# A change to a kernel

A Trainium2 kernel in raw Bass. Each change is traced through the code before it is run; then its result is given, and at the end why.

## The inputs

From the reference program:

~~~python
D_MODEL = 1024
BATCH = 1
SEQ = 512
DEPTH = 2
GRID_W = 64
CTX_LEN = 256
POOL_W = 256
POOL_WINDOWS = (2, 4, 8, 16)
POOL_GROUP = POOL_W // len(POOL_WINDOWS)
CONV_W = 256
CONV_K = 31
DIFF_W = 256
DIFF_HEADS = 4
DIFF_DH = DIFF_W // (2 * DIFF_HEADS)
NA_W = 256
NA_HEADS = 4
NA_DH = NA_W // NA_HEADS
NA_ROWS = 8
NA_COLS = 16
D_MIX = POOL_W + CONV_W + DIFF_W + NA_W
D_FF = 2816
N_MOD = 9
ROPE_BASE = 10000.0
EPS = 1e-6
LN_EPS = 1e-5
Q_BLOCK = 128
NEG_INF = -1e30
OFF_POOL = 0
OFF_CONV = OFF_POOL + POOL_W
OFF_DIFF = OFF_CONV + 2 * CONV_W
OFF_NA = OFF_DIFF + 3 * DIFF_W
D_IN = OFF_NA + 3 * NA_W
kernel_name = "hybrid_parallel_mixer_dit_block"
_drawn_inputs = setup_inputs
def setup_inputs(seed: int = 0) -> dict:
    key = jax.random.key(seed)
    ks = jax.random.split(key, 23)
    nrm = lambda k, shape, s: jax.random.normal(k, shape, jnp.float32) * s
    L, D = DEPTH, D_MODEL
    return {
        'x': nrm(ks[0], (BATCH, SEQ, D), 1.0),
        'c': nrm(ks[1], (BATCH, D), 1.0),
        'ctx': nrm(ks[2], (BATCH, CTX_LEN, D), 1.0),
        'c_ctx': nrm(ks[3], (D,), 1.0),
        'w_mod': nrm(ks[4], (L, D, N_MOD * D), 0.5 * D ** -0.5),
        'b_mod': nrm(ks[5], (L, N_MOD * D), 0.02),
        'g_norm': 1.0 + nrm(ks[6], (L, 3, D), 0.1),
        'ffn_in': nrm(ks[7], (L, 2, D, 2 * D_FF), D ** -0.5),
        'ffn_out': nrm(ks[8], (L, 2, D_FF, D), D_FF ** -0.5),
        'w_in': nrm(ks[9], (L, D, D_IN), D ** -0.5),
        'w_out': nrm(ks[10], (L, D_MIX, D), D_MIX ** -0.5),
        'pool_w': nrm(ks[11], (L, len(POOL_WINDOWS), POOL_GROUP, POOL_GROUP), POOL_GROUP ** -0.5),
        'pool_scale': 1.0 + nrm(ks[12], (L, POOL_W), 0.1),
        'conv_dw': nrm(ks[13], (L, CONV_K, CONV_W), CONV_K ** -0.5),
        'conv_dw_b': nrm(ks[14], (L, CONV_W), 0.02),
        'conv_ln_g': 1.0 + nrm(ks[15], (L, CONV_W), 0.1),
        'conv_ln_b': nrm(ks[16], (L, CONV_W), 0.02),
        'conv_pw': nrm(ks[17], (L, CONV_W, CONV_W), CONV_W ** -0.5),
        'conv_pw_b': nrm(ks[18], (L, CONV_W), 0.02),
        'diff_lambda': nrm(ks[19], (L, 4, DIFF_DH), 0.1),
        'diff_subln_g': 1.0 + nrm(ks[20], (L, 2 * DIFF_DH), 0.1),
        'na_rpb': nrm(ks[21], (L, NA_HEADS, 2 * NA_ROWS - 1, 2 * NA_COLS - 1), 0.1),
        'g_final': 1.0 + nrm(ks[22], (D,), 0.1),
    }
def setup_inputs(seed=0):
    import zlib
    import numpy as np
    out = dict(_drawn_inputs(seed))
    spreads = {}
    factors = {'pool_scale': 2.944,
     'conv_dw_b': 8.0,
     'conv_ln_g': 3.703,
     'conv_ln_b': 23.158,
     'conv_pw_b': 8.0,
     'diff_lambda': 5.851,
     'diff_subln_g': 3.66,
     'na_rpb': 45.157}
    for name, (base, spread) in spreads.items():
        noise = np.random.default_rng([zlib.crc32(name.encode()), seed]).standard_normal(out[name].shape)
        drawn = base * np.exp(spread * noise) if base else spread * noise
        out[name] = jnp.asarray(drawn.astype(out[name].dtype))
    for name, factor in factors.items():
        out[name] = (out[name] * factor).astype(out[name].dtype)
    return out
~~~

## The kernel

This version passes the check below. Parts that the changes do not touch are left out, as marked.

~~~python
import math
import numpy as np
import concourse.bass as bass
from concourse import mybir
F32 = mybir.dt.float32
F32R = mybir.dt.float32r
ALU = mybir.AluOpType
ACT = mybir.ActivationFunctionType
AX_X = mybir.AxisListType.X
P = 128
D = 1024
LAYERS = 2
LAT = 512
CTX = 256
TOK = LAT + CTX
DC = D // P
# ... lines 17 to 19 left out
N_MOD = 9
# ... lines 21 to 30 left out
DH = 64
DIFF_DH = 32
# ... lines 33 to 59 left out
        self.name, self.layer, self.half, self.group = name, layer, half, group
        self.pairs, self.kc, self.tokens, self.first = pairs, kc, tokens, first
        self.next_kc = 0
        self.after_norm = name == "mix_in" or name == "up" and group == 0
def plan_phases():
    out, unit = [], 0
    def add(name, layer, half, group, pairs, kc, tokens):
# ... lines 67 to 72 left out
    for layer in range(LAYERS):
        last = layer == LAYERS - 1
        for half in range(2):
# ... lines 76 to 154 left out
class Tally:
    def __init__(self, engine, sems):
        self.engine, self.sems, self.n = engine, sems, {}
    def wait(self, name, more=1):
        self.n[name] = self.n.get(name, 0) + more
        self.engine.wait_ge(self.sems[name], self.n[name])
    def skip(self, name, more=1):
        self.n[name] = self.n.get(name, 0) + more
# ... lines 163 to 165 left out
def trunk(nc, xT, cond, w_mod, b_mod, gains, g_final, w_up, w_down, w_in, w_out, pool_w, conv_pw,
          conv_vec, conv_taps, lam_in, subln, rpb, consts, rope, pool_inv, masks, out):
    sems = {name: nc.alloc_semaphore(name) for name in SEMAPHORES}
    cursor = [((nc.sbuf_base + 31) // 32) * 32]
    def place(name, shape, dtype=F32, at=None):
        size = 4 * int(np.prod(shape[1:]))
        at = (at + 31) // 32 * 32 if at is not None else None
        if at is None:
            at = cursor[0]
            cursor[0] = at + (size + 31) // 32 * 32
        return nc.alloc_sbuf_tensor_at(name, shape, dtype, offset=at)
# ... lines 177 to 189 left out
    mod_vec = place("mod_vec", [P, 2, LAYERS * N_MOD * DC])
# ... lines 191 to 195 left out
    scale1 = place("scale1", [P, 2, DC])
    gates = place("gates", [P, 2, DC])
    eps_t = place("eps_t", [P, 2])
# ... lines 199 to 209 left out
    nmax = place("nmax", [P, 4])
    esum = place("esum", [P, 4])
# ... lines 212 to 217 stand in the diff
    sq = [place(f"sq{s}", [P, TOK]) for s in range(2)]
# ... lines 219 to 224 stand in the diff
    pool_sb = place("pool_sb", [P, WC, P], at=at_ssq + 4 * WC * W)
    at_y = cursor[0]
    y_hi = place("y_hi", [P, DC, TOK], F32R)
    y_lo = place("y_lo", [P, DC, TOK], F32R)
# ... lines 229 to 235 left out
    first_rows = [place(f"first_rows{i}", [P, 2 * MOD_COLS], at=at_y + c * 4 * TOK) for i, c in enumerate((DC - 1, 2 * DC - 1))]
# ... lines 237 to 265 left out
    roots = [turn[:, 0:LAT // 4], turn[:, LAT // 4:LAT // 2]]
    spread = [turn[:, LAT:2 * LAT], turn[:, LAT // 2:LAT]]
# ... lines 268 to 275 left out
    def halves(tokens):
        return ((0, LAT, 0), (LAT, TOK, 1)) if tokens == TOK else ((0, LAT // 2, 0), (LAT // 2, LAT, 0))
# ... lines 278 to 295 left out
    def mod_chunk(layer, i):
        return (layer * N_MOD + i) * DC
# ... lines 298 to 313 left out
    with nc.Block() as block:
        @block.sync
        def _(sp):
# ... lines 317 to 328 left out
            def stack_heads(layer):
                scored = scores_before(layer)
                per_head = diff_scores(layer) // HEADS
                for h in range(HEADS):
# ... lines 333 to 343 left out
                    for s in range(2):
                        c = h // 2
                        rows = slice(DIFF_DH * ((2 * h + s) % 4), DIFF_DH * ((2 * h + s) % 4) + DIFF_DH)
# ... lines 347 to 388 left out
        def _(pool):
# ... lines 390 to 412 left out
            def mixer(layer, mods_before):
# ... lines 414 to 422 left out
                pool.wait_ge(sems["y_lo"], y_count(layer, 1))
# ... lines 424 to 426 left out
                def step(instruction):
# ... lines 428 to 431 left out
                for c, inv in enumerate((act_buf, hid_buf)):
# ... lines 433 to 440 left out
                    if c == 0:
                        step(pool.tensor_tensor(pool_a[DH:P, 1:n - 1], pool_b[DH:P, 0:n - 2], pool_b[DH:P, 2:n], ALU.add))
                        halves = (pool_b, pool_a)
                    else:
# ... lines 445 to 447 left out
                        halves = (pool_b, pool_a)
                    for g, buf in enumerate(halves):
                        rows = slice(DH * g, DH * g + DH)
# ... lines 451 to 461 left out
                def mask_band(h, row):
# ... lines 463 to 465 left out
                    pool.tensor_tensor(bands[h][:, :, :], bands[h][:, :, :], m,
                                       (ALU.mult, ALU.add)[row]).then_inc(sems[("band_step", "band_ready")[row]], 1)
# ... lines 468 to 473 left out
                def qk_low(n_split, c):
                    pool.wait_ge(sems["qk_hi"], 4 * layer + n_split + 1)
                    w = TOK if c >= WC or layer < LAYERS - 1 else LAT
                    pool.tensor_tensor(qk_lo[:, c, 0:w], z[:, DIFF_Q + c, 0:w], qk_hi[c][:, 0:w].bitcast(F32),
                                       ALU.subtract).then_inc(sems["qk_lo"], 1)
                pool.wait_ge(sems["rope_done"], layer + 1)
                load_band(HEADS - 1)
                for k, (kind, h, tiles, ctx, last) in enumerate(attention_steps(layer < LAYERS - 1)):
# ... lines 482 to 494 left out
                    pool.tensor_tensor(e_sb[:, e, keys], e_sb[:, e, keys], factor, ALU.mult).then_inc(sems["half_scaled"], 1)
            def normalize(tokens):
                a, b, _ = halves(tokens)[1]
                norms[0] += 1
# ... lines 499 to 505 stand in the diff
            pool.wait_ge(sems[f"mod_first{MOD_FIRST - 1}"], 16)
            fetch_mod(MOD_FIRST, wait=False)
            fetched = MOD_FIRST + 1
            for n_phase, (p, (b0, n)) in enumerate(zip(PHASES, MOD_PLAN)):
# ... lines 510 to 524 left out
        def _(act):
            t = Tally(act, sems)
            def split_hi(p, i, s, ahead):
                kc = ahead
                if not kc:
# ... lines 530 to 532 left out
                act.activation(w_hi[s][:, 0:kc, :], raw[s][:, 0:kc, :], ACT.Copy).then_inc(sems["split_hi"], 1)
            def square(src, s, tokens, wait_buffer):
                if wait_buffer is not None:
                    act.wait_ge(sems["sum_squares"], wait_buffer)
                act.activation(sq[s][:, 0:tokens], src, ACT.Square).then_inc(sems["square"], 1)
            def root(tokens, half):
# ... lines 539 to 545 stand in the diff
                act.activation(rstd[:, a:b], spread[1][:, 0:b - a], ACT.Copy).then_inc(sems["rstd_copied"], 1)
# ... lines 547 to 567 stand in the diff
            def first_copy(j):
                t.wait("first_sum")
                if j >= 2:
                    act.wait_ge(sems["first_turn"], j - 1)
# ... lines 572 to 593 stand in the diff
            t.wait("const_rows", 3)
            t.wait("cond_silu")
            act.wait_ge(sems["first_pad"], 14)
            act.activation(cact_pad[:, :, 0:2], cact[:, :, :].rearrange("p t k -> p k t"), ACT.Copy).then_inc(sems["first_pad"], 1)
# ... lines 598 to 600 left out
            ssq_made[0] += DC - 1
            for s in range(2):
# ... lines 603 to 609 stand in the diff
            t.wait("inputs", 16 * 9)
            def up(p, mods):
                n = p.tokens
                h0 = hidden[0]
                pair0 = p.first // 2
                def body(i, ahead):
                    act.wait_ge(sems["unit_done"], 2 * i + (p.first + 1))
                    act.activation(like_unit(act_buf[:, 0:n], n, is_flat(p, i)), of_unit(0, n, is_flat(p, i)), ACT.Silu).then_inc(sems["slot_free0"], 1)
                    split_hi(p, i, 0, ahead)
                    split_hi(p, i, 1, ahead)
                    act.wait_ge(sems["slot_free1"], i + (pair0 + 1))
                    act.activation(h_hi[:, i, 0:n], hid_buf[:, 0:n], ACT.Copy).then_inc(sems["hidden_hi"], 1)
                act.wait_ge(sems["y_lo"], y_made[0])
                for a, b, _ in segments(p, mods):
# ... lines 624 to 629 left out
            def down(p, mods, squares):
                n = p.tokens
                pair0 = p.first // 2
                s0 = ssq_made[0]
                def body(i, ahead):
                    for s in range(2):
                        split_hi(p, i, s, ahead)
                        if squares:
                            act.wait_ge(sems[slot_free[s]], i + (pair0 + 1))
                            start = isinstance(i, int) and i == 0
                            square(x[:, 2 * i + s, 0:n], s, n, None if start else 2 * i + (s0 + s - 1))
                for a, b, _ in segments(p, mods):
# ... lines 642 to 645 left out
                    else:
                        with loop(act, a, b) as i:
                            body(i, p.kc)
            def down_last(p, norm):
                i, s0 = p.pairs - 1, ssq_made[0]
                (a0, b0, _), (a1, b1, _) = halves(p.tokens)
                for s in range(2):
                    t.wait("updated")
                    act.wait_ge(sems["sum_squares"], s0 + 2 * i + s - 1)
                    act.activation(sq[s][:, a0:b0], x[:, 2 * i + s, a0:b0], ACT.Square).then_inc(sems["square"], 1)
                root(p.tokens, 0)
                def second_square(s):
                    act.wait_ge(sems[slot_free[s]], p.first // 2 + i + 1)
                    act.activation(sq[s][:, a1:b1], x[:, 2 * i + s, a1:b1], ACT.Square).then_inc(sems["square"], 1)
                split_hi(p, i, 0, p.next_kc)
# ... lines 661 to 667 stand in the diff
                    if m < 2:
                        second_square(m)
# ... lines 670 to 678 stand in the diff
            def mix_in(p):
                def body(i, tokens, func, ahead):
# ... lines 681 to 685 left out
                for a, b, tokens in z_segments(p.layer):
                    func = ACT.Sigmoid if a == CONV_G // 2 else ACT.Copy
                    if b - a == 1:
                        body(a, tokens, func, p.kc if b < p.pairs else p.next_kc)
                    else:
                        with loop(act, a, b) as i:
                            body(i, tokens, func, p.kc)
            def mixer(layer):
# ... lines 694 to 697 left out
                def copy_values(k):
                    act.wait_ge(sems["v_turned"], layer * (TOK // P) + k + 1)
                    act.activation(v_sb[:, k, :], turn[:, 0:512], ACT.Copy).then_inc(sems["v_ready0"], 1)
                def qk_hi_part(c):
                    w = TOK if c >= WC else n
                    act.activation(qk_hi[c][:, 0:w], z[:, DIFF_Q + c, 0:w], ACT.Copy).then_inc(sems["qk_hi"], 1)
                def conv_squares():
                    act.wait_ge(sems["pool_d"], WC * (layer + 1))
                    for c in range(WC):
                        t.wait("conv_cent")
                        act.activation((act_buf, hid_buf)[c][:, 0:n], sq[c][:, 0:n], ACT.Square).then_inc(sems["conv_sq"], 1)
                def conv_root_and_pool():
                    t.wait("conv_var")
                    act.activation(rquad[:, 0:n // 4], outs[:, 0:n // 4], ACT.Sqrt, bias=eps_t[:, 1:2], scale=1.0 / W).then_inc(sems["conv_sqrt"], 1)
                    for c in range(WC):
                        t.wait("pool_mm")
                        act.activation(z[:, POOL_U + c, 0:n], (turn, outs)[c][:, 0:n], ACT.Identity,
                                       scale=cvecs[:, layer, 4, c:c + 1]).then_inc(sems["pool_out"], 1)
                def conv_silu():
                    for c in range(WC):
                        t.wait("conv_norm")
                        act.activation(sq[c][:, 0:n], sq[c][:, 0:n], ACT.Silu, bias=cvecs[:, layer, 2, c:c + 1],
                                       scale=cvecs[:, layer, 1, c:c + 1]).then_inc(sems["conv_act"], 1)
                def conv_bias(c):
                    t.wait("conv_pw")
                    act.activation(z[:, 2 * c, 0:n], outs[:, 0:n], ACT.Identity,
                                   bias=cvecs[:, layer, 3, c:c + 1]).then_inc(sems["conv_out"], 1)
# ... lines 725 to 739 left out
                def exponentials(k, s):
                    kind, h, tiles, ctx, _ = steps[k]
# ... lines 742 to 816 left out
                    act.activation(y_hi[:, m, 0:n], mixed[m][:, 0:n], ACT.Copy).then_inc(sems["y_hi"], 1)
# ... lines 818 to 832 left out
        def _(dve):
            t = Tally(dve, sems)
            y_made, ssq_made, squares_made, hidden = [0], [0], [0], [0]
            def split_lo(p, i, s, ahead):
                kc = ahead
# ... lines 838 to 840 left out
                dve.tensor_tensor(w_lo[s][:, 0:kc, :], raw[s][:, 0:kc, :], w_hi[s][:, 0:kc, :].bitcast(F32),
                                  ALU.subtract).then_inc(sems["split_lo"], 1)
# ... lines 843 to 858 left out
            def mod_quarters(b):
                dve.wait_ge(sems["mod_turned"], b - (MOD_FIRST - 1))
                dve.tensor_reduce(mod_quads[:, :], mod_turn[:, :, :].rearrange("p t (n q) -> p (t n) q", q=QUAD), AX_X,
                                  ALU.add).then_inc(sems["mod_quads"], 1)
            def mod_finish(b):
                dve.wait_ge(sems["mod_sum"], b - (MOD_FIRST - 1))
                dve.tensor_tensor(mod_diag[:, :, :], mod_ps.rearrange("p (n a) -> p n a", a=P // QUAD),
                                  quad_of[:, :].rearrange("p (n a) -> p n a", n=1).to_broadcast([P, 4, P // QUAD]),
                                  ALU.mult).then_inc(sems["mod_diagonal"], 1)
                dve.wait_ge(sems["mod_diagonal"], 2 * b - (2 * MOD_FIRST - 1))
                dve.tensor_reduce(mod_out[:, :], mod_diag[:, :, :], AX_X, ALU.add).then_inc(sems["mod_diagonal"], 1)
                dve.wait_ge(sems["mod_diagonal"], 2 * b - (2 * MOD_FIRST - 2))
                dve.tensor_tensor(mod_vec[:, :, bass.ds(2 * b, 2)], mod_out[:, :].rearrange("p (t c) -> p t c", t=2),
                                  mod_bias[:, :, bass.ds(2 * b, 2)].to_broadcast([P, 2, 2]),
                                  ALU.add).then_inc(sems["mod_vec"], 1)
            def add_squares(m_first, s, tokens, made):
                if m_first:
                    dve.tensor_copy(ssq[:, 0:tokens], sq[s][:, 0:tokens]).then_inc(sems["sum_squares"], 1)
                else:
                    dve.wait_ge(sems["sum_squares"], made)
                    dve.tensor_tensor(ssq[:, 0:tokens], ssq[:, 0:tokens], sq[s][:, 0:tokens], ALU.add).then_inc(sems["sum_squares"], 1)
            def invert_root(tokens, half):
# ... lines 881 to 887 stand in the diff
                mods_ready(layer, 3 * norm + 1)
                a = mod_chunk(layer, 3 * norm + 1)
                for tok in range(2):
# ... lines 891 to 917 stand in the diff
            def up(p, b0, mods):
                n = p.tokens
                pair0 = p.first // 2
                h0 = hidden[0]
                def body(i, ahead, with_mod):
# ... lines 923 to 928 left out
                    dve.wait_ge(sems["slot_free0"], i + (pair0 + 1))
                    if h0 or not isinstance(i, int) or i:
                        dve.wait_ge(sems["hidden_lo"], i + h0)
                    else:
                        dve.wait_ge(sems["y_lo"], y_made[0])
                    flat = is_flat(p, i)
                    dve.tensor_tensor(like_unit(hid_buf[:, 0:n], n, flat), like_unit(act_buf[:, 0:n], n, flat), of_unit(1, n, flat),
                                      ALU.mult).then_inc(sems["slot_free1"], 1)
                    split_lo(p, i, 1, ahead)
                    dve.wait_ge(sems["hidden_hi"], i + (h0 + 1))
                    dve.tensor_tensor(h_lo[:, i, 0:n], hid_buf[:, 0:n], h_hi[:, i, 0:n].bitcast(F32), ALU.subtract).then_inc(sems["hidden_lo"], 1)
# ... lines 940 to 948 left out
            def down(p, b0, mods, squares, gate):
# ... lines 950 to 953 left out
                if p.group == 0:
                    dve.tensor_scalar(gates[:, :, :], mod_vec[:, :, a:a + DC], 1.0 if p.name == "mix_out" else 0.5, None,
                                      ALU.mult).then_inc(sems["gates_ready"], 1)
# ... lines 957 to 983 left out
            def final_half(half):
                a, b, _ = halves(LAT)[half]
# ... lines 986 to 989 left out
            def down_last(p, b0, mods, norm):
# ... lines 991 to 1002 left out
                def add_square(half):
                    lo, hi, _ = parts[half]
                    dve.wait_ge(sems["square"], q0 + 2 * i + 1 + 2 * half)
                    dve.wait_ge(sems["sum_squares"], s0 + 2 * i + half)
                    dve.tensor_tensor(ssq[:, lo:hi], ssq[:, lo:hi], sq[0][:, lo:hi], ALU.add).then_inc(sems["sum_squares"], 1)
# ... lines 1008 to 1021 left out
                if norm is None:
# ... lines 1023 to 1027 left out
                def after(m):
                    if m == 0:
                        second_update(0)
                        split_lo(p, i, 0, p.next_kc)
                    if m == 1:
                        second_update(1)
                    if m == 2:
# ... lines 1035 to 1043 stand in the diff
                taps = [0]
                with_ctx = layer < LAYERS - 1
                conv_out = CONV_OUT if with_ctx else LAT
                def convolve(n):
                    for _ in range(n):
# ... lines 1049 to 1053 left out
                        if k == 0:
                            ins = dve.tensor_scalar(conv_acc[c][:, 0:conv_out], src, w, cvecs[:, layer, 0, c:c + 1], ALU.mult, ALU.add)
# ... lines 1056 to 1060 left out
                def rope(chunk, table):
                    half = DIFF_DH // 4
                    part = z[:, chunk, 0:LAT]
                    dve.stream_shuffle(sq[0][:, 0:LAT], part, [d ^ half for d in range(DIFF_DH)]).then_inc(sems["rope_step"], 1)
                    dve.tensor_tensor(sq[1][:, 0:LAT], part, rope_t[:, table, :], ALU.mult).then_inc(sems["rope_step"], 1)
                    t.wait("rope_step", 2)
                    dve.tensor_tensor(sq[0][:, 0:LAT], sq[0][:, 0:LAT], rope_t[:, table + 1, :], ALU.mult).then_inc(sems["rope_step"], 1)
                    t.wait("rope_step")
                    dve.tensor_tensor(part, sq[1][:, 0:LAT], sq[0][:, 0:LAT], ALU.add).then_inc(sems["rope_step"], 1)
# ... lines 1070 to 1074 left out
                for u in range(Z_UNITS):
                    split_lo(p, u // 2, u % 2, p.kc if u < Z_UNITS - 2 else p.next_kc)
                    if u == 3:
                        copied(2)
                        copied(3)
                        for c in range(WC):
                            for kind, (a, b) in kinds(TOK if with_ctx else LAT):
                                at = a + HALO * (kind + 1)
                                dve.tensor_tensor(conv_u[:, c, at:at + b - a], z[:, CONV_A + c, a:b],
                                                  z[:, CONV_G + c, a:b], ALU.mult).then_inc(sems["conv_u"], 1)
# ... lines 1085 to 1113 left out
            def mixer(layer):
# ... lines 1115 to 1142 left out
                spread = value_jobs(with_ctx)[-2][-1]
                def maxima(k, s):
                    kind, h, tiles, ctx, _ = steps[k]
# ... lines 1146 to 1164 left out
                def scale_probs(k):
                    kind, h, tiles, ctx, _ = steps[k]
# ... lines 1167 to 1208 left out
                for m in MIX_ORDER:
# ... lines 1210 to 1213 left out
                    t.wait("y_hi")
                    dve.tensor_tensor(y_lo[:, m, 0:n], mixed[m][:, 0:n], y_hi[:, m, 0:n].bitcast(F32), ALU.subtract).then_inc(sems["y_lo"], 1)
                y_made[0] += DC
            t.wait("cond_silu")
            def first_split(s):
                dve.wait_ge(sems["split_hi"], s + 1)
                dve.tensor_tensor(w_lo[s][:, 0:DC, :], raw[s][:, 0:DC, :], w_hi[s][:, 0:DC, :].bitcast(F32), ALU.subtract).then_inc(sems["split_lo"], 1)
            def first_mods(j):
                t.wait("first_turn")
                part = slice(2 * j, 2 * j + 2)
                for tok in range(2):
                    dve.tensor_tensor(mod_vec[:, tok, 0:2 * DC].rearrange("p (w m) -> p w m", w=2)[:, :, part], first_out[j][:, :, :, tok],
                                      mod_bias[:, 0, 0:2 * DC].rearrange("p (w m) -> p w m", w=2)[:, :, part],
                                      ALU.add).then_inc(sems["mod_vec"], 1)
                dve.wait_ge(sems["mod_vec"], 2 * j + 2)
                for tok in range(2):
                    ins = dve.scalar_tensor_tensor(scale1[:, tok, part], mod_vec[:, tok, DC + 2 * j:DC + 2 * j + 2], 1.0,
                                                   gain[:, 0, part], ALU.add, ALU.mult)
                ins.then_inc(sems["first_scale"], 1)
            def first_y():
                (a0, b0, _), (a1, b1, _) = halves(TOK)
                for m in range(DC + 1):
# ... lines 1236 to 1259 stand in the diff
                dve.wait_ge(sems["square"], m + 1)
                add_squares(m == 0, m % 2, TOK, m)
# ... lines 1262 to 1269 left out
            dve.tensor_reduce(quad_of[:, :], blocks, AX_X, ALU.add).then_inc(sems["quadsum"], 1)
            dve.tensor_reduce(mod_turn[:, 0, 0:QUAD], ident[:, :].rearrange("p (a q) -> p q a", q=QUAD), AX_X,
                              ALU.add).then_inc(sems["quadsum"], 1)
# ... lines 1273 to 1290 left out
        def _(pe):
            t = Tally(pe, sems)
            y_made, hidden, ssq_made, squares_made = [0], [0], [0], [0]
# ... lines 1294 to 1304 left out
            def norm_reduce(tokens, half):
                a, b, _ = halves(tokens)[half]
                q = (b - a) // 4
                for src, last in ((ssq, False), (sq[1], True)):
                    pe.wait_ge(sems["square" if last else "sum_squares"], (squares_made if last else ssq_made)[0])
                    for g in range(4):
                        mm = pe.matmul(roots[half][32 * g:32 * g + 32, 0:q], ones[:, 0:32], src[:, a + q * g:a + q * g + q],
                                       start=not last, stop=last)
                mm.then_inc(sems["norm_sum"], 1)
            def norm_spread(tokens, half):
                a, b, _ = halves(tokens)[half]
                q = (b - a) // 4
# ... lines 1317 to 1323 stand in the diff
                    pe.wait_ge(sems[f"mod_first{b}"], 16)
                if j:
                    pe.wait_ge(sems["first_rows"], j)
                else:
                    pe.wait_ge(sems["first_pad"], 15)
                for k in range(DC):
                    g = k % 4
# ... lines 1331 to 1336 stand in the diff
                        at = MOD_COLS * w + P * c
                        mm = pe.matmul(first_out[j][:, w, c, :], first_rows[j % 2][:, at:at + P], kind_of[:, :], start=True, stop=True)
                mm.then_inc(sems["first_turn"], 1)
            def run_last(p, b0, with_mod, rhs_hi, rhs_lo):
                i = p.pairs - 1
                (a0, c0, _), (a1, c1, _) = halves(p.tokens)
                for s in range(2):
                    pe.wait_ge(sems["split_lo"], 2 * i + p.first + s + 1)
                    pe.wait_ge(sems[slot_free[s]], p.first // 2 + i)
                    for k in range(p.kc):
                        mm = product(s, k, p.kc, rhs_hi, rhs_lo, [(a0, c0, 0)])
# ... lines 1348 to 1350 left out
                for s in range(2):
                    for k in range(p.kc):
                        if s == 0 and k == p.kc // 3:
# ... lines 1354 to 1360 stand in the diff
                ssq_made[0] += 1
                squares_made[0] += 2
            def run(p, b0, mods, rhs_hi, rhs_lo, ready, made):
                pair0 = p.first // 2
                def body(i, first, with_mod, tokens):
                    def unit_ready(s):
                        pe.wait_ge(sems["split_lo"], 2 * i + (p.first + s + 1))
                        if pair0 or not first:
                            pe.wait_ge(sems[slot_free[s]], i + pair0)
                    if first and p is PHASES[0]:
                        for k in range(p.kc):
                            pe.wait_ge(sems[ready], made + 2 * k + 2)
                            for s in range(2):
                                if k == 0:
                                    unit_ready(s)
# ... lines 1376 to 1383 stand in the diff
                        for half, (a, b, _) in enumerate(parts):
# ... lines 1385 to 1391 stand in the diff
                                        if k == 0 and half == 0:
                                            unit_ready(s)
                                        if s == 0:
                                            pe.wait_ge(sems[ready], made + half * DC + k + 1)
                                        mm = product(s, k, p.kc, rhs_hi, rhs_lo, [(a, b, a)])
                                        if k == p.kc - 1 and half == len(parts) - 1:
                                            mm.then_inc(sems["unit_done"], 1)
                        pe.wait_ge(sems[ready], made + 2 * DC)
                    elif first and p.name == "mix_out":
                        t.wait("head_sq")
                        for s, lo, hi in ((0, 0, 2), (None, 0, 0), (0, 2, 4), (1, 0, 4), (0, 4, 7), (1, 4, 7), (0, 7, 8), (1, 7, 8)):
                            if s is None:
                                for a, b in spans(tokens):
                                    mm = pe.matmul(turn[:, a:b], pairsum[:, :], act_buf[:, a:b], start=True, stop=True)
# ... lines 1406 to 1438 left out
            def mixer(layer):
# ... lines 1440 to 1474 left out
                def conv_spread():
# ... lines 1476 to 1478 left out
                    for g in range(4):
                        row, rows = (pick[:, g - 1, :], P) if g else (ones[0:1, :], 1)
# ... lines 1481 to 1495 left out
                def scores(k, s):
                    kind, h, tiles, ctx, _ = steps[k]
# ... lines 1498 to 1505 left out
                    else:
                        rows = slice(DH * (h % 2), DH * (h % 2) + DH)
# ... lines 1508 to 1542 left out
                def head_values(h, part, i, n_iter):
                    rows = slice(DH * (h % 2), DH * (h % 2) + DH)
# ... lines 1545 to 1558 left out
                def transpose_probs(k, s):
                    kind, h, tiles, ctx, _ = steps[k]
# ... lines 1561 to 1606 left out
                t.skip("head_out")
                t.skip("exp", 2)
                pe.wait_ge(sems["exp"], t.n["exp"])
            t.wait("cond_silu")
            t.wait("const_rows", 3)
            ssq_made[0] += DC - 1
# ... lines 1613 to 1622 stand in the diff
                    if p.name != "up" or p.group == 0:
                        made = y_made[0] - (DC if p.name == "mix_out" else 2 * DC)
                    run(p, b0 - p.after_norm, mods, y_hi, y_lo, "y_lo", made)
                    if p.name == "mix_in":
                        mixer(p.layer)
                        y_made[0] += DC
                    if p.name == "mix_out":
                        y_made[0] += 2 * DC
# ... lines 1631 to 1641 left out
def _weight_units(w, groups=1):
    rows, cols = w.shape
    return w.reshape(groups, rows // groups // P, P, cols // P, P).transpose(0, 3, 2, 1, 4)
def _constants():
# ... lines 1646 to 1656 left out
    scale = np.float32(DIFF_DH ** -0.5)
# ... lines 1658 to 1670 left out
def _layout(x, c, ctx, c_ctx, w_mod, b_mod, g_norm, ffn_in, ffn_out, w_in, w_out, pool_w, pool_scale,
            conv_dw, conv_dw_b, conv_ln_g, conv_ln_b, conv_pw, conv_pw_b, diff_lambda, diff_subln_g,
            na_rpb, g_final):
    tokens = np.concatenate([x[0], ctx[0]], 0)
# ... lines 1675 to 1678 left out
    bias = _feature_major(b_mod.reshape(-1))
# ... lines 1680 to 1711 left out
~~~

## The check

Each version is built for the chip and then run in the instruction-level simulator with its race detector on. The run must end, and the outputs must be finite and agree with the reference within bounds. A version can fail by a data race, a semaphore race, a deadlock, NaN or inf, wrong values, a read of memory that it has not written, or a refusal by the build. The simulator fills memory that was never written with NaN and refuses most reads of bytes that still belong to an earlier tile.

## Change 1, to the kernel above

~~~diff
--- before.py
+++ after.py
@@ -212,6 +212,7 @@
     rsum = place("rsum", [P, 4])
     nrsum = place("nrsum", [P, 4])
     pick = place("pick", [P, 3, P])
+    warm = place("warm", [P, 1])
     act_buf = place("act_buf", [P, TOK])
     hid_buf = place("hid_buf", [P, TOK])
     at_sq = cursor[0]
@@ -219,6 +220,7 @@
     at_rstd = cursor[0]
     rstd = place("rstd", [P, POOL_LEN])
     rquad = rstd[:, 0:TOK // 4]
+    rquads = [rstd[:, 0:LAT // 4], rstd[:, LAT // 4:LAT // 2]]
     at_ssq = cursor[0]
     ssq = place("ssq", [P, TOK])
     pw_sb = place("pw_sb", [P, WC, W], at=at_ssq)
@@ -499,7 +501,7 @@
                 pool.wait_ge(sems["rstd_copied"], norms[0])
                 for m in range(DC):
                     if m >= 2:
-                        pool.wait_ge(sems["affine"], 2 * DC * (norms[0] - 1) + DC + m - 1 if norms[0] > 1 else 2 * m - 2)
+                        pool.wait_ge(sems["affine"], DC * (norms[0] - 1) + m - 1)
                     pool.tensor_tensor(sq[m % 2][:, a:b], x[:, m, a:b], rstd[:, a:b], ALU.mult).then_inc(sems["normed1"], 1)
             norms = [0]
             normalize(TOK)
@@ -539,7 +541,7 @@
                 a, b, _ = halves(tokens)[half]
                 q = (b - a) // 4
                 t.wait("norm_sum")
-                act.activation(rquad[:, 0:q], roots[half][:, 0:q], ACT.Sqrt, bias=eps_t[:, 0:1], scale=1.0 / D).then_inc(sems["norm_sqrt"], 1)
+                act.activation(rquads[half][:, 0:q], roots[half][:, 0:q], ACT.Sqrt, bias=eps_t[:, 0:1], scale=1.0 / D).then_inc(sems["norm_sqrt"], 1)
             def copy_spread(tokens):
                 a, b, _ = halves(tokens)[1]
                 t.wait("spread1")
@@ -547,21 +549,28 @@
             def make_y(layer, norm, tokens, after=None):
                 t.wait("scale_ready")
                 shift = mod_chunk(layer, 3 * norm)
-                for half, (a, b, k) in enumerate(halves(tokens)):
-                    for m in range(DC):
-                        buf = (act_buf, hid_buf)[m % 2]
-                        t.wait(f"normed{half}")
-                        if m >= 2:
-                            act.wait_ge(sems["y_lo"], y_made[0] + half * DC + m - 1)
-                        act.activation(buf[:, a:b], sq[m % 2][:, a:b], ACT.Identity,
-                                       bias=mod_vec[:, k, shift + m:shift + m + 1],
-                                       scale=scale1[:, k, m:m + 1]).then_inc(sems["affine"], 1)
-                        t.wait("affine")
-                        if half == 0:
-                            act.activation(y_hi[:, m, a:b], buf[:, a:b], ACT.Copy).then_inc(sems["y_hi"], 1)
-                            if after:
-                                after(m)
+                a, b, k = halves(tokens)[0]
+                for m in range(DC):
+                    t.wait("normed0")
+                    act.activation(y_hi[:, m, a:b], sq[m % 2][:, a:b], ACT.Identity,
+                                   bias=mod_vec[:, k, shift + m:shift + m + 1]).then_inc(sems["y_hi"], 1)
+                    if after:
+                        after(m)
+                a, b, k = halves(tokens)[1]
+                for m in range(DC):
+                    buf = (act_buf, hid_buf)[m % 2]
+                    t.wait("normed1")
+                    if m >= 2:
+                        act.wait_ge(sems["y_lo"], y_made[0] + DC + m - 1)
+                    act.activation(buf[:, a:b], sq[m % 2][:, a:b], ACT.Identity, bias=mod_vec[:, k, shift + m:shift + m + 1],
+                                   scale=scale1[:, k, m:m + 1]).then_inc(sems["affine"], 1)
+                    t.wait("affine")
+                    act.activation(y_hi[:, m, a:b], buf[:, a:b], ACT.Copy).then_inc(sems["y_hi"], 1)
+                if norm != 1:
+                    load_silu()
                 y_made[0] += 2 * DC
+            def load_silu():
+                act.activation(warm[:, :], eps_t[:, 0:1], ACT.Silu)
             y_made = [0]
             ssq_made = [0]
             hidden = [0]
@@ -572,22 +581,23 @@
                 act.activation(first_rows[j % 2][:, :], first_ps, ACT.Copy).then_inc(sems["first_rows"], 1)
             def first_y():
                 (a0, b0, _), (a1, b1, _) = halves(TOK)
+                first_copy(0)
                 for m in range(DC):
                     buf = (act_buf, hid_buf)[m % 2]
                     if m % 2 == 0:
-                        first_copy(m // 2)
                         t.wait("first_scale")
                     t.wait("normed0")
+                    act.activation(y_hi[:, m, a0:b0], sq[m % 2][:, a0:b0], ACT.Identity, bias=mod_vec[:, 0, m:m + 1]).then_inc(sems["y_hi"], 1)
+                    if m % 2 == 0 and m < DC - 2:
+                        first_copy(m // 2 + 1)
+                    t.wait("normed1")
                     if m >= 2:
                         act.wait_ge(sems["y_lo"], 2 * m - 2)
-                    act.activation(buf[:, a0:b0], sq[m % 2][:, a0:b0], ACT.Identity, bias=mod_vec[:, 0, m:m + 1],
-                                   scale=scale1[:, 0, m:m + 1]).then_inc(sems["affine"], 1)
-                    t.wait("affine")
-                    act.activation(y_hi[:, m, a0:b0], buf[:, a0:b0], ACT.Copy).then_inc(sems["y_hi"], 1)
-                    t.wait("normed1")
                     act.activation(buf[:, a1:b1], sq[m % 2][:, a1:b1], ACT.Identity, bias=mod_vec[:, 1, m:m + 1],
                                    scale=scale1[:, 1, m:m + 1]).then_inc(sems["affine"], 1)
-                    t.skip("affine")
+                    t.wait("affine")
+                    act.activation(y_hi[:, m, a1:b1], buf[:, a1:b1], ACT.Copy).then_inc(sems["first_hi"], 1)
+                load_silu()
                 y_made[0] += 2 * DC
             t.wait("cond", 16)
             act.activation(cact[:, :, :], cvec[:, :, :], ACT.Silu).then_inc(sems["cond_silu"], 1)
@@ -603,7 +613,6 @@
                 act.wait_ge(sems[raw_loaded[s]], 16)
                 act.activation(w_hi[s][:, 0:DC, :], raw[s][:, 0:DC, :], ACT.Copy).then_inc(sems["split_hi"], 1)
             root(TOK, 0)
-            t.wait("spread0")
             root(TOK, 1)
             copy_spread(TOK)
             first_y()
@@ -661,7 +670,6 @@
                 if norm is None:
                     second_square(0)
                     second_square(1)
-                    t.wait("spread0")
                     root(p.tokens, 1)
                     return
                 def after(m):
@@ -670,9 +678,8 @@
                     if m == 2:
                         split_hi(p, i, 1, p.next_kc)
                     if m == 3:
-                        t.wait("spread0")
                         root(p.tokens, 1)
-                    if m == 6:
+                    if m == 5:
                         copy_spread(p.tokens)
                 make_y(*norm, p.tokens, after)
                 ssq_made[0] += DC
@@ -881,7 +888,7 @@
                 a, b, _ = halves(tokens)[half]
                 q = (b - a) // 4
                 t.wait("norm_sqrt")
-                dve.reciprocal(rquad[:, 0:q], rquad[:, 0:q]).then_inc(sems["rstd"], 1)
+                dve.reciprocal(rquads[half][:, 0:q], rquads[half][:, 0:q]).then_inc(sems["rstd"], 1)
             def mods_ready(layer, i):
                 dve.wait_ge(sems["mod_vec"], (mod_chunk(layer, i) + DC) // 2)
             def make_scale(layer, norm):
@@ -891,27 +898,24 @@
                     ins = dve.scalar_tensor_tensor(scale1[:, tok, :], mod_vec[:, tok, a:a + DC], 1.0,
                                                    gain[:, 3 * layer + norm, :], ALU.add, ALU.mult)
                 ins.then_inc(sems["scale_ready"], 1)
-            def make_y(tokens, after=None):
-                (a0, b0, _), (a1, b1, _) = halves(tokens)
+            def make_y(layer, norm, tokens, after=None):
+                (a0, b0, k0), (a1, b1, k1) = halves(tokens)
+                shift = mod_chunk(layer, 3 * norm)
+                t.wait("scale_ready")
                 t.wait("spread0")
                 for m in range(DC + 1):
                     if m < DC:
-                        if m >= 2:
-                            t.wait("affine")
-                        dve.tensor_tensor(sq[m % 2][:, a0:b0], x[:, m, a0:b0], spread[0][:, 0:b0 - a0], ALU.mult).then_inc(sems["normed0"], 1)
+                        dve.scalar_tensor_tensor(sq[m % 2][:, a0:b0], x[:, m, a0:b0], scale1[:, k0, m:m + 1], spread[0][:, 0:b0 - a0],
+                                                 ALU.mult, ALU.mult).then_inc(sems["normed0"], 1)
                     if m:
                         t.wait("y_hi")
-                        buf = (act_buf, hid_buf)[(m - 1) % 2]
-                        dve.tensor_tensor(y_lo[:, m - 1, a0:b0], buf[:, a0:b0], y_hi[:, m - 1, a0:b0].bitcast(F32),
-                                          ALU.subtract).then_inc(sems["y_lo"], 1)
+                        dve.scalar_tensor_tensor(y_lo[:, m - 1, a0:b0], sq[(m - 1) % 2][:, a0:b0], mod_vec[:, k0, shift + m - 1:shift + m],
+                                                 y_hi[:, m - 1, a0:b0].bitcast(F32), ALU.add, ALU.subtract).then_inc(sems["y_lo"], 1)
                     if after:
                         after(m)
-                t.skip("affine", 2)
                 for m in range(DC):
-                    t.wait("affine")
+                    t.wait("y_hi")
                     buf = (act_buf, hid_buf)[m % 2]
-                    dve.tensor_copy(y_hi[:, m, a1:b1], buf[:, a1:b1]).then_inc(sems["y_hi"], 1)
-                    t.wait("y_hi")
                     dve.tensor_tensor(y_lo[:, m, a1:b1], buf[:, a1:b1], y_hi[:, m, a1:b1].bitcast(F32),
                                       ALU.subtract).then_inc(sems["y_lo"], 1)
                 y_made[0] += 2 * DC
@@ -1035,9 +1039,9 @@
                         add_square(1)
                     if m == 3:
                         split_lo(p, i, 1, p.next_kc)
-                    if m == 5:
+                    if m == 4:
                         invert_root(p.tokens, 1)
-                make_y(p.tokens, after)
+                make_y(*norm, p.tokens, after)
             def mix_in(p):
                 layer = p.layer
                 t.n["zeros"] = layer
@@ -1236,24 +1240,22 @@
                     if m < DC:
                         if m % 2 == 0:
                             first_mods(m // 2)
-                        if m >= 2:
-                            dve.wait_ge(sems["affine"], 2 * m - 3)
                         if m == 0:
                             t.wait("spread0")
-                        dve.tensor_tensor(sq[m % 2][:, a0:b0], x[:, m, a0:b0], spread[0][:, 0:b0 - a0], ALU.mult).then_inc(sems["normed0"], 1)
+                        if m % 2 == 0:
+                            dve.wait_ge(sems["first_scale"], m // 2 + 1)
+                        dve.scalar_tensor_tensor(sq[m % 2][:, a0:b0], x[:, m, a0:b0], scale1[:, 0, m:m + 1], spread[0][:, 0:b0 - a0],
+                                                 ALU.mult, ALU.mult).then_inc(sems["normed0"], 1)
                     if m == 0:
                         first_split(1)
                     if m:
                         t.wait("y_hi")
+                        dve.scalar_tensor_tensor(y_lo[:, m - 1, a0:b0], sq[(m - 1) % 2][:, a0:b0], mod_vec[:, 0, m - 1:m],
+                                                 y_hi[:, m - 1, a0:b0].bitcast(F32), ALU.add, ALU.subtract).then_inc(sems["y_lo"], 1)
+                        t.wait("first_hi")
                         buf = (act_buf, hid_buf)[(m - 1) % 2]
-                        dve.tensor_tensor(y_lo[:, m - 1, a0:b0], buf[:, a0:b0], y_hi[:, m - 1, a0:b0].bitcast(F32),
-                                          ALU.subtract).then_inc(sems["y_lo"], 1)
-                        dve.wait_ge(sems["affine"], 2 * m)
-                        dve.tensor_copy(y_hi[:, m - 1, a1:b1], buf[:, a1:b1]).then_inc(sems["first_hi"], 1)
-                        t.wait("first_hi")
                         dve.tensor_tensor(y_lo[:, m - 1, a1:b1], buf[:, a1:b1], y_hi[:, m - 1, a1:b1].bitcast(F32),
                                           ALU.subtract).then_inc(sems["y_lo"], 1)
-                t.skip("affine", 2 * DC)
                 y_made[0] += 2 * DC
             t.wait("first_in", 32)
             for m in range(DC - 1):
@@ -1317,7 +1319,7 @@
                 t.wait("rstd")
                 for g in range(4):
                     row, rows = (pick[:, g - 1, :], P) if g else (ones[0:1, :], 1)
-                    mm = pe.matmul(spread[half][:, q * g:q * g + q], row, rquad[0:rows, 0:q], start=True, stop=True)
+                    mm = pe.matmul(spread[half][:, q * g:q * g + q], row, rquads[half][0:rows, 0:q], start=True, stop=True)
                 mm.then_inc(sems[f"spread{half}"], 1)
             def first_mods(j):
                 for b in (j, MOD_FIRST // 2 + j):
@@ -1331,6 +1333,7 @@
                     mm = pe.matmul(first_ps[QUAD * g:QUAD * g + QUAD, :], cact_pad[:, k, :], mod_start[:, j::MOD_FIRST // 2, k, :],
                                    start=(k < 4), stop=(k >= 4))
                 mm.then_inc(sems["first_sum"], 1)
+            def first_turn(j):
                 pe.wait_ge(sems["first_rows"], j + 1)
                 for w in range(2):
                     for c in range(MOD_COLS // P):
@@ -1354,7 +1357,7 @@
                             ssq_made[0] += DC - 1
                             squares_made[0] += DC
                             norm_reduce(p.tokens, 0)
-                        if s == 1 and k == 0:
+                        if s == 0 and k == p.kc // 3 + 5:
                             norm_spread(p.tokens, 0)
                         mm = product(s, k, p.kc, rhs_hi, rhs_lo, [(a1, c1, LAT)])
                     mm.then_inc(sems["unit_done"], 1)
@@ -1376,8 +1379,10 @@
                                 mm = product(s, k, p.kc, rhs_hi, rhs_lo, even_spans(tokens))
                                 if k == p.kc - 1:
                                     mm.then_inc(sems["unit_done"], 1)
-                            if k % 2 == 0 and k < DC - 2:
-                                first_mods(1 + k // 2)
+                            if k in (1, 3):
+                                first_mods(2 + k // 2)
+                            if k in (2, 4):
+                                first_turn(1 + k // 2)
                         t.wait("inputs", 16 * 9)
                     elif first and p.after_norm:
                         parts = [h for h in halves(p.tokens) if h[1] <= tokens]
@@ -1385,7 +1390,7 @@
                             for step in range(LAG[half] + p.kc):
                                 if half == 0 and step == 3 and pair0:
                                     norm_reduce(p.tokens, 1)
-                                if half == 0 and step == 6 and pair0:
+                                if half == 0 and step == 5 and pair0:
                                     norm_spread(p.tokens, 1)
                                 for s, k in ((0, step), (1, step - LAG[half])):
                                     if 0 <= k < p.kc:
@@ -1613,10 +1618,14 @@
             squares_made[0] += DC
             pe.wait_ge(sems["pick"], 4)
             norm_reduce(TOK, 0)
+            first_mods(0)
+            t.wait("norm_sqrt")
+            norm_reduce(TOK, 1)
             norm_spread(TOK, 0)
-            norm_reduce(TOK, 1)
+            first_turn(0)
             norm_spread(TOK, 1)
-            first_mods(0)
+            first_mods(1)
+            first_turn(1)
             y_made[0] += 2 * DC
             for p, (b0, mods) in zip(PHASES, MOD_PLAN):
                 if p.name in ("up", "mix_in", "mix_out"):
~~~

### Trace

**1. The diff, in order.**
- Allocation: new SBUF `warm` [P,1]; `rquads` gives two 128-column views of `rstd`, one per half.
- Pool `normalize`: the `affine` threshold becomes `DC * (norms[0] - 1) + m - 1`.
- ACT `root`: writes `rquads[half]`.
- ACT `make_y`: half 0 writes `y_hi` straight from `sq` with a bias; half 1 goes through `act_buf`/`hid_buf`; `load_silu` is added.
- ACT `first_y`: `first_copy(0)` moves to the head, later copies come one pair early, and half 1 writes `y_hi` with `first_hi`.
- ACT start and `down_last`: `t.wait("spread0")` is removed three times; `copy_spread` moves from m 6 to m 5.
- DVE: `invert_root` uses `rquads`; `make_y` and `first_y` use `scalar_tensor_tensor` with `scale1` and `mod_vec`; `invert_root` moves from m 5 to m 4.
- PE: `norm_spread` reads `rquads`; `first_mods` is split into `first_mods` and `first_turn`; spreads move earlier; the start sequence is reordered.

**2. `rquads` and the removed `spread0` waits.** Does root 1 overwrite bytes that the spread of half 0 still reads? Half 0 of TOK has q = 512/4 = 128, so it uses `rstd[:, 0:128]`; half 1 has q = 64 and starts at column 128. They are disjoint. The later `rstd[:, a:b]` with a = 512 is clear of both. With LAT tokens, q is 64 in each half and the copy covers columns 256 to 512. The removed waits are not needed for these bytes.

**3. PSUM bank of the roots.** `roots[0]` is `turn[:, 0:128]` and `roots[1]` is `turn[:, 128:256]`, so both lie in the same 2 KiB stretch of 512 fp32 columns. The Trainium skill's PSUM page makes a TensorE write beside a ScalarE read of one bank and quadrant a collision. At the start, could `norm_reduce(TOK, 1)` write while ACT takes the square root of `roots[0]`? The new `t.wait("norm_sqrt")` on PE asks for 1, which the completed half 0 Sqrt supplies. `norm_spread(TOK, 0)` writes `turn[:, 512:1024]`, the next bank. `norm_spread(TOK, 1)` writes the roots' bank after `t.wait("rstd")` at 2, hence after both Sqrts.

**4. The start sequence on PE and ACT, by hand.** PE runs, in queue order:
- `norm_reduce(TOK, 0)`: `norm_sum` = 1.
- `first_mods(0)`: after its input waits, `first_sum` = 1.
- `t.wait("norm_sqrt")` at 1, then `norm_reduce(TOK, 1)`: `norm_sum` = 2.
- `norm_spread(TOK, 0)`: waits `rstd` 1, raises `spread0` to 1.
- `first_turn(0)`: `pe.wait_ge(sems["first_rows"], j + 1)`, so it needs `first_rows` ≥ 1.
- `norm_spread(TOK, 1)`: waits `rstd` 2, raises `spread1` to 1.

ACT runs:
- `root(TOK, 0)`: `norm_sum` 1, then `norm_sqrt` = 1.
- `root(TOK, 1)`: `norm_sum` 2, then `norm_sqrt` = 2.
- `copy_spread(TOK)`: `t.wait("spread1")`, so it needs `spread1` ≥ 1.
- `first_y()`, whose first statement is `first_copy(0)`, ending in `.then_inc(sems["first_rows"], 1)`.

Who raises `first_rows` to 1 before PE reaches `first_turn(0)`? The only printed increment is in `first_copy`, first called after `copy_spread`. Who raises `spread1`? The printed increment is `mm.then_inc(sems[f"spread{half}"], 1)` in `norm_spread`, and its half 1 call stands behind `first_turn(0)`. So PE holds at `first_rows` 0 wanting 1, and ACT holds at `spread1` 0 wanting 1, each being the other's producer.

**5. Could something break that cycle?** An unseen increment of `first_rows` would have to exist. The counts argue against it: `first_turn(j)` wants j + 1 and `first_mods(j)` wants j, which match exactly one increment per `first_copy`. An extra early increment would let `first_turn(0)` read `first_rows[0]` before it is copied. In the old order PE did `norm_spread(TOK, 1)` before `first_mods(0)`, which contained that wait, so `spread1` came first and ACT could proceed. PE may pull weight loads ahead of matmuls, but the Trainium skill's TensorE page states that matmuls start and complete in program order, so the later spread matmuls cannot pass the blocked ones. The cycle holds on every schedule.

**6. What DVE and Pool do meanwhile.** DVE inverts both halves, then enters `first_y` and calls `first_mods(0)`, which waits `first_turn`; that never comes. Pool waits `rstd_copied`, raised at the end of `copy_spread`. Neither feeds the stuck pair.

**7. DVE `make_y`, half 0.** Is `sq[0]` rewritten at m = 2 while ACT still reads it for m = 0? Trip 1 waited the first `y_hi`, ACT's completed read of `sq[0]`, and DVE's own read for `y_lo` precedes on its queue. At trip 7 the rewrite of `sq[1]` follows `y_hi` 6, which is chunk 5. That closes by `t.wait("y_hi")`.

**8. Counts of `affine`.** Each norm now yields 8 increments, all from half 1. For `norms[0]` = 1 and m = 2, Pool waits 1, chunk 0; for m = 7 it waits 6, chunk 5. For the second norm m = 2 gives 9. The new formula agrees.

**9. Later spreads.** In `run_last`, kc = 8, as in `mix_out`, puts the spread at k = 2 + 5 = 7, inside the loop. In `run`, the spread at step 5 needs DVE's `invert_root` after m 4, which needs ACT's root after m 3, which needs the reduce at step 3. PE reaches step 3 after `y_lo` of chunk 2. ACT's `copy_spread` at m 5 then finds its producer; no cycle arises there.

**10. `warm`.** It is only written, from `eps_t`; nobody reads it, and the [P,1] output is an ordinary SBUF operand for ACT.

**11. Weighing.** The buffer and count changes close. The start order does not: `first_turn(0)` before `norm_spread(TOK, 1)` on PE meets `copy_spread(TOK)` before `first_copy(0)` on ACT. This is met before any y chunk is made and does not depend on timing. The forecast is a deadlock.

Verdict before the run: it deadlocks (chance of passing: 3 in 100).

### Result

The version deadlocked.

~~~text
DeadlockException: Deadlock detected!
simulate(): machine quiescent with 51 timeline(s) still parked — deadlock:
  core 0 I-1514: parked on SemWait { wait: SyncWait { sync_type: semaphore, id: 155, ant_name: Some("spread1"), wait_mode: sem_ge_imm, wait_value: Some(1), wait_reg: None }, receive_overhead_ns: 8 }
  core 0 I-17210: parked on SemWait { wait: SyncWait { sync_type: semaphore, id: 138, ant_name: Some("split_lo"), wait_mode: sem_ge_reg, wait_value: None, wait_reg: Some("SP_tmp_181") }, receive_overhead_ns: 0 }
  core 0 I-3908: parked on SemWait { wait: SyncWait { sync_type: semaphore, id: 125, ant_name: Some("first_turn"), wait_mode: sem_ge_imm, wait_value: Some(1), wait_reg: None }, receive_overhead_ns: 7 }
  core 0 I-8451: parked on SemWait { wait: SyncWait { sync_type: semaphore, id: 124, ant_name: Some("first_rows"), wait_mode: sem_ge_imm, wait_value: Some(1), wait_reg: None }, receive_overhead_ns: 29 }
[cut]
~~~

## Trying a fix

Step 4 found this cycle. The message's `spread1` wait for 1 is ACT's in `copy_spread`; the `first_rows` wait for 1 is PE's in `first_turn(0)`; DVE's `first_turn` wait is downstream. `norm_spread(TOK, 1)` must precede `first_turn(0)`, restoring only the old relative order.

~~~diff
--- before.py
+++ after.py
@@ -1623,6 +1623,6 @@
             norm_reduce(TOK, 1)
             norm_spread(TOK, 0)
+            norm_spread(TOK, 1)
             first_turn(0)
-            norm_spread(TOK, 1)
             first_mods(1)
             first_turn(1)
~~~

With both spreads ahead of `first_turn(0)`, ACT gets `spread1`, finishes `copy_spread` and makes `first_copy(0)`. `first_turn(1)` then needs `first_rows` 2, supplied after chunk 0's `y_hi`. The calls at k 1 to 4 also find their producers, and no count changes. The placement of `first_ps` is not printed, so the early `first_mods(0)` could still hide a PSUM fault. Later norm phases have not run yet either, but their counts close. Chance of passing: 83 in 100.

The patched version failed with a data race.

~~~text
RaceCondition: Single-core race (core 0)
WRITE(sq1_92) without proper synchronization with prior op READ(sq1_92) which is DVE instruction #25, but this WRITE is only synchronized with DVE instructions through #23.
Prior Instruction I-3932 : DVE TensorScalarPtr wait:S[y_hi]>=2 out=[dt.float32r@y_lo_98_set+768:[[6144, 128], [1, 512]]] in=[dt.float32@sq1_92_set:[[768, 128], [1, 512]], dt.float32@mod_vec_64_set+1:[[288, 128], [1, 1]], dt.float32@y_hi_97_set+768:[[6144, 128], [1, 512]]] op0=AluOpType.add reverse0=False op1=AluOpType.subtract reverse1=False apply_transpose=False is_tensor_scalar_addr=False is_scalar_tensor_tensor=True is_tensor_tensor_scan=False negate_second_output=False  update:S[y_lo]++1
[cut]
~~~

### A second try, on top of the first

The first fault is gone: DVE has passed its `first_turn` wait in `first_y`, and a second fault shows. The prior op reads `sq1` for chunk 1's `y_lo` at `y_hi` 2; the writer's line is cut. From `first_scale` 2's instruction as #23, `normed0` of chunk 2 is #24 and that read #25. The unsynchronized writer is thus very likely DVE's `normed0` of chunk 3, #27: odd chunks lack the `first_scale` wait, and `y_hi` proves only ACT's read. The change set this off by making DVE reread `sq`, which trace step 7 wrongly trusted to queue order. DVE must wait for its own `y_lo` before rewriting the buffer: `2 * m - 2` in `first_y`, with two increments per chunk, and `y_made[0] + m - 1` in `make_y`, which repeats the slip.

~~~diff
--- before.py
+++ after.py
@@ -906,4 +906,6 @@
                 for m in range(DC + 1):
                     if m < DC:
+                        if m >= 2:
+                            dve.wait_ge(sems["y_lo"], y_made[0] + m - 1)
                         dve.scalar_tensor_tensor(sq[m % 2][:, a0:b0], x[:, m, a0:b0], scale1[:, k0, m:m + 1], spread[0][:, 0:b0 - a0],
                                                  ALU.mult, ALU.mult).then_inc(sems["normed0"], 1)
@@ -1245,4 +1247,6 @@
                         if m % 2 == 0:
                             dve.wait_ge(sems["first_scale"], m // 2 + 1)
+                        if m >= 2:
+                            dve.wait_ge(sems["y_lo"], 2 * m - 2)
                         dve.scalar_tensor_tensor(sq[m % 2][:, a0:b0], x[:, m, a0:b0], scale1[:, 0, m:m + 1], spread[0][:, 0:b0 - a0],
                                                  ALU.mult, ALU.mult).then_inc(sems["normed0"], 1)
~~~

Each wait counts exactly the `y_lo` increments that DVE has already issued, so it covers the read of chunk m - 2, cannot deadlock, and leaves every later increment ordered after it. After the half 0 loops, ACT's `y_lo` waits or those in `up` order later writers of `sq`. The remaining risk is another race in the later norm phases, which have not run yet, or a base in `y_made` changed by left-out lines. Chance of passing: 84 in 100.

The patched version passed the check.

The run confirms the order of both queues and the added `y_lo` waits in the simulator; no chip ran the patched version. The patch cures both faults. It gives up issuing `first_turn(0)` before `norm_spread(TOK, 1)`. The first try's "must precede" is too strong: calling `first_copy(0)` before `copy_spread(TOK)` on ACT would also break the cycle. In `first_y` the new wait is redundant at even m, where `first_scale` already orders the read, and `2 * m - 3` would cover that read at odd m. The `make_y` hunk was not tested alone.

## Why change 1 failed

The first fault's rule is from the code: each engine passes its waits in order, so no wait may stand before the increment that its own producer needs. The kernel before change 1 was protected because `norm_spread(TOK, 1)` preceded `first_mods(0)`, which held the `first_rows` wait. A chip would hang too (not run); the Trainium skill's page on hangs lists unsatisfiable semaphore waits as a cause.

The second fault's rule is shown by the race message read with the code, since the writer's line is cut: the check does not take queue order on DVE as proof that a read has ended before a later write to the same bytes. An increment made by the read or by a later compute instruction of that engine has to be waited for, directly or through another engine, or an explicit drain has to stand between. The message reports a missing order and no wrong value, so whether a chip would meet this fault is not shown here. Before the change DVE computed half 0's `y_lo` from `act_buf` and `hid_buf`; ACT was then the reader of `sq`, and DVE's `affine` wait covered it.

The trace in hindsight. The forecast of a deadlock was right, and step 4 decided it by listing both queues; step 5 rightly excluded an escape, and the first result confirms step 6's `first_turn` wait.

Step 11's "The buffer and count changes close" is refuted by the second run. Step 7 made that slip: it let DVE's own read of `sq` close by "precedes on its queue". It argued this for `make_y`, while the race appeared in `first_y`, where the trace did not examine the same reuse. The patched version adds the wait in both places.

Step 8's `affine` thresholds 1, 6 and 9 recount correctly. Step 9 took "kc = 8" for `run_last`; the phase plan is left out, so that value is a guess.

To carry over. When a change splits or reorders work on engines that wait for each other, write each queue's waits and increments side by side and check that no wait stands before the increment that the other engine needs to produce its answer. When a change makes an engine read a buffer that it also rewrites, look for a wait that counts that read, or a later compute instruction of the same engine, or for an explicit drain, before the rewrite.
